# Reordered opening loads with a finer first weight group, deferred early work, and a column-split tail in the last down projection

A Trainium2 kernel in Tile, reviewed for correctness before it was run.

## The reference

~~~python
import math
import jax, jax.numpy as jnp
from jax import lax
import numpy as np
D_MODEL = 1024
BATCH = 1
SEQ = 256
DEPTH = 2
CHUNK = 64
HEAD_DIM = 64
H_A = 8
LEFT_CHUNKS = 8
REL_MAX = 256
H_B = 4
H_C = 8
H_IDX = 4
D_IDX = 64
TOPK_MAX = 256
H_X = 4
MEM_LEN = 256
D_FF = -(-8 * D_MODEL // (3 * 256)) * 256
QB = 128
ROPE_THETA = 10000.0
EPS = 1e-6
W_A = H_A * HEAD_DIM
W_B = H_B * 2 * HEAD_DIM
W_C = H_C * HEAD_DIM
IN_SPLITS = (W_A, W_A, W_A, W_B, W_B, W_B, W_C, W_C, W_C, H_IDX * D_IDX, D_IDX, H_IDX, 3 * D_MODEL)
N_IN = 3 * W_A + 3 * W_B + 3 * W_C + H_IDX * D_IDX + D_IDX + H_IDX + 3 * D_MODEL
REL_TABLE = CHUNK + REL_MAX
kernel_name = 'hybrid_chunk_causal_encoder'
def rmsnorm(x, g):
    x32 = x.astype(jnp.float32)
    y = x32 * lax.rsqrt(jnp.mean(x32 * x32, axis=-1, keepdims=True) + EPS)
    return y.astype(x.dtype) * g
def rope_tables(seq):
    pos = jnp.arange(seq, dtype=jnp.float32)
    inv = ROPE_THETA ** (-jnp.arange(0, HEAD_DIM, 2, dtype=jnp.float32) / HEAD_DIM)
    ang = pos[:, None] * inv[None, :]
    return jnp.cos(ang), jnp.sin(ang)
def apply_rope(x, cos, sin):
    extra = x.ndim - 3
    shp = (cos.shape[0],) + (1,) * extra + (cos.shape[1],)
    c = cos.reshape(shp).astype(x.dtype)
    s = sin.reshape(shp).astype(x.dtype)
    x1, x2 = jnp.split(x, 2, axis=-1)
    return jnp.concatenate([x1 * c - x2 * s, x2 * c + x1 * s], axis=-1)
def masked_softmax(scores, mask):
    return jax.nn.softmax(jnp.where(mask, scores.astype(jnp.float32), -jnp.inf), axis=-1)
def chunk_band_attention(q, k, v, rel_bias):
    b, s, h, d = q.shape
    nc = s // CHUNK
    band = LEFT_CHUNKS + 1
    pad = ((0, 0), (LEFT_CHUNKS * CHUNK, 0), (0, 0), (0, 0))
    kp = jnp.pad(k, pad)
    vp = jnp.pad(v, pad)
    i = jnp.arange(CHUNK)[:, None]
    j = jnp.arange(band * CHUNK)[None, :]
    rel = jnp.clip(LEFT_CHUNKS * CHUNK + i - j, -(CHUNK - 1), REL_MAX) + (CHUNK - 1)
    bias = rel_bias[:, rel].astype(jnp.float32)
    key_off = jnp.arange(band * CHUNK) // CHUNK - LEFT_CHUNKS
    scale = d ** -0.5
    def one_chunk(n):
        start = n * CHUNK
        qn = lax.dynamic_slice_in_dim(q, start, CHUNK, axis=1)
        kn = lax.dynamic_slice_in_dim(kp, start, band * CHUNK, axis=1)
        vn = lax.dynamic_slice_in_dim(vp, start, band * CHUNK, axis=1)
        sc = jnp.einsum('bqhd,bkhd->bhqk', qn, kn).astype(jnp.float32) * scale + bias[None]
        valid = (n + key_off >= 0)[None, None, None, :]
        p = masked_softmax(sc, valid).astype(v.dtype)
        return jnp.einsum('bhqk,bkhd->bqhd', p, vn)
    o = lax.map(one_chunk, jnp.arange(nc))
    return o.transpose(1, 0, 2, 3, 4).reshape(b, s, h * d)
def diff_attention(q, k, v, lam, lambda_init, subln):
    b, s, h, _, d = q.shape
    key_chunk = jnp.arange(s) // CHUNK
    scale = d ** -0.5
    def one_block(n):
        qn = lax.dynamic_slice_in_dim(q, n * QB, QB, axis=1)
        sc = jnp.einsum('bqhcd,bkhcd->bhcqk', qn, k).astype(jnp.float32) * scale
        q_chunk = (n * QB + jnp.arange(QB)) // CHUNK
        valid = key_chunk[None, :] <= q_chunk[:, None]
        p = masked_softmax(sc, valid)
        a = p[:, :, 0] - lam * p[:, :, 1]
        return jnp.einsum('bhqk,bkhe->bqhe', a.astype(v.dtype), v)
    o = lax.map(one_block, jnp.arange(s // QB))
    o = o.transpose(1, 0, 2, 3, 4).reshape(b, s, h, 2 * d)
    o = rmsnorm(o, subln) * (1.0 - lambda_init)
    return o.reshape(b, s, h * 2 * d)
def dsa_attention(q, k, v, q_idx, k_idx, w_idx, topk):
    b, s, h, d = q.shape
    key_pos = jnp.arange(s)
    gather = jax.vmap(lambda t, idx: t[idx])
    scale = d ** -0.5
    def one_chunk(n):
        start = n * CHUNK
        qn = lax.dynamic_slice_in_dim(q, start, CHUNK, axis=1)
        qi = lax.dynamic_slice_in_dim(q_idx, start, CHUNK, axis=1)
        wi = lax.dynamic_slice_in_dim(w_idx, start, CHUNK, axis=1).astype(jnp.float32)
        logits = jnp.einsum('bqhd,bsd->bqhs', qi, k_idx).astype(jnp.float32) * D_IDX ** -0.5
        score = jnp.einsum('bqhs,bqh->bqs', jax.nn.relu(logits), wi)
        admissible = key_pos < start + CHUNK
        score = jnp.where(admissible[None, None, :], score, -jnp.inf)
        vals, idx = lax.top_k(score, topk)
        valid = jnp.isfinite(vals)
        kg = gather(k, idx)
        vg = gather(v, idx)
        sc = jnp.einsum('bqhd,bqkhd->bhqk', qn, kg).astype(jnp.float32) * scale
        p = masked_softmax(sc, valid[:, None]).astype(v.dtype)
        return jnp.einsum('bhqk,bqkhd->bqhd', p, vg)
    o = lax.map(one_chunk, jnp.arange(s // CHUNK))
    return o.transpose(1, 0, 2, 3, 4).reshape(b, s, h * d)
def memory_cross_attention(hn, mem_n, w_q, w_kv, w_o):
    b, s, _ = hn.shape
    m = mem_n.shape[1]
    q = (hn @ w_q).reshape(b, s, H_X, HEAD_DIM)
    kv = (mem_n @ w_kv).reshape(b, m, 2, H_X, HEAD_DIM)
    sc = jnp.einsum('bqhd,bmhd->bhqm', q, kv[:, :, 0]).astype(jnp.float32) * HEAD_DIM ** -0.5
    p = jax.nn.softmax(sc, axis=-1).astype(hn.dtype)
    o = jnp.einsum('bhqm,bmhd->bqhd', p, kv[:, :, 1]).reshape(b, s, H_X * HEAD_DIM)
    return o @ w_o
def swiglu(hn, w_gu, w_down):
    g, u = jnp.split(hn @ w_gu, 2, axis=-1)
    return (jax.nn.silu(g) * u) @ w_down
def setup_inputs(seed: int = 0) -> dict:
    key = jax.random.key(seed)
    ks = jax.random.split(key, 20)
    def normal(k, shape, scale):
        return jax.random.normal(k, shape, jnp.float32) * scale
    def gain(k, shape):
        return 1.0 + normal(k, shape, 0.05)
    return {
        'x': normal(ks[0], (BATCH, SEQ, D_MODEL), 1.0),
        'mem': normal(ks[1], (BATCH, MEM_LEN, D_MODEL), 1.0),
        'norm_mix': gain(ks[2], (DEPTH, D_MODEL)),
        'w_in': normal(ks[3], (DEPTH, D_MODEL, N_IN), D_MODEL ** -0.5),
        'rel_bias_a': normal(ks[4], (DEPTH, H_A, REL_TABLE), 0.5),
        'lambda_vecs': normal(ks[5], (DEPTH, 4, HEAD_DIM), 0.1),
        'subln_b': gain(ks[6], (DEPTH, 2 * HEAD_DIM)),
        'w_up_a': normal(ks[7], (DEPTH, W_A, D_MODEL), W_A ** -0.5),
        'w_up_b': normal(ks[8], (DEPTH, W_B, D_MODEL), W_B ** -0.5),
        'w_up_c': normal(ks[9], (DEPTH, W_C, D_MODEL), W_C ** -0.5),
        'w_out': normal(ks[10], (DEPTH, D_MODEL, D_MODEL), D_MODEL ** -0.5),
        'norm_cross': gain(ks[11], (DEPTH, D_MODEL)),
        'w_q_x': normal(ks[12], (DEPTH, D_MODEL, H_X * HEAD_DIM), D_MODEL ** -0.5),
        'w_kv_x': normal(ks[13], (DEPTH, D_MODEL, 2 * H_X * HEAD_DIM), D_MODEL ** -0.5),
        'w_o_x': normal(ks[14], (DEPTH, H_X * HEAD_DIM, D_MODEL), (H_X * HEAD_DIM) ** -0.5),
        'norm_ffn': gain(ks[15], (DEPTH, D_MODEL)),
        'w_gu': normal(ks[16], (DEPTH, D_MODEL, 2 * D_FF), D_MODEL ** -0.5),
        'w_down': normal(ks[17], (DEPTH, D_FF, D_MODEL), D_FF ** -0.5),
        'mem_norm': gain(ks[18], (D_MODEL,)),
        'final_norm': gain(ks[19], (D_MODEL,)),
    }
def reference(x, mem, norm_mix, w_in, rel_bias_a, lambda_vecs, subln_b, w_up_a, w_up_b, w_up_c,
              w_out, norm_cross, w_q_x, w_kv_x, w_o_x, norm_ffn, w_gu, w_down, mem_norm, final_norm):
    b, s, _ = x.shape
    topk = min(TOPK_MAX, s // 4)
    cos, sin = rope_tables(s)
    offsets = [int(o) for o in np.cumsum(IN_SPLITS)[:-1]]
    mem_n = rmsnorm(mem, mem_norm)
    shp_a = (b, s, H_A, HEAD_DIM)
    shp_b = (b, s, H_B, 2, HEAD_DIM)
    shp_c = (b, s, H_C, HEAD_DIM)
    for l in range(DEPTH):
        xn = rmsnorm(x, norm_mix[l])
        (qa, ka, va, qb, kb, vb, qc, kc, vc, qi, ki, wi, gates) = jnp.split(xn @ w_in[l], offsets, axis=-1)
        o_a = chunk_band_attention(qa.reshape(shp_a), ka.reshape(shp_a), va.reshape(shp_a), rel_bias_a[l])
        lam_init = 0.8 - 0.6 * math.exp(-0.3 * l)
        lv = lambda_vecs[l].astype(jnp.float32)
        lam = jnp.exp(jnp.sum(lv[0] * lv[1])) - jnp.exp(jnp.sum(lv[2] * lv[3])) + lam_init
        o_b = diff_attention(apply_rope(qb.reshape(shp_b), cos, sin), apply_rope(kb.reshape(shp_b), cos, sin),
                             vb.reshape(b, s, H_B, 2 * HEAD_DIM), lam, lam_init, subln_b[l])
        o_c = dsa_attention(apply_rope(qc.reshape(shp_c), cos, sin), apply_rope(kc.reshape(shp_c), cos, sin),
                            vc.reshape(shp_c),
                            apply_rope(qi.reshape(b, s, H_IDX, D_IDX), cos, sin),
                            apply_rope(ki[:, :, None, :], cos, sin)[:, :, 0],
                            wi * H_IDX ** -0.5, topk)
        g = jax.nn.sigmoid(gates).reshape(b, s, 3, D_MODEL)
        y = (g[:, :, 0] * (o_a @ w_up_a[l]) + g[:, :, 1] * (o_b @ w_up_b[l])
             + g[:, :, 2] * (o_c @ w_up_c[l]))
        x = x + y @ w_out[l]
        x = x + memory_cross_attention(rmsnorm(x, norm_cross[l]), mem_n, w_q_x[l], w_kv_x[l], w_o_x[l])
        x = x + swiglu(rmsnorm(x, norm_ffn[l]), w_gu[l], w_down[l])
    return rmsnorm(x, final_norm)
_drawn_inputs = setup_inputs
def setup_inputs(seed=0):
    import zlib
    import numpy as np
    out = dict(_drawn_inputs(seed))
    spreads = {}
    factors = {'norm_cross': 5.987, 'mem_norm': 4.193}
    for name, (base, spread) in spreads.items():
        noise = np.random.default_rng([zlib.crc32(name.encode()), seed]).standard_normal(out[name].shape)
        drawn = base * np.exp(spread * noise) if base else spread * noise
        out[name] = __import__('jax').numpy.asarray(drawn.astype(out[name].dtype))
    for name, factor in factors.items():
        out[name] = (out[name] * factor).astype(out[name].dtype)
    return out
~~~

## The kernel before

This version passed the check below.

~~~python
import math
from collections import deque
from contextlib import ExitStack, nullcontext
import numpy as np
import concourse.bacc as bacc
import concourse.bass as bass
import concourse.tile as tile
from concourse import mybir
from concourse.masks import make_identity
F32 = mybir.dt.float32
F32R = mybir.dt.float32r
AF = mybir.ActivationFunctionType
ALU = mybir.AluOpType
AX = mybir.AxisListType
P = 128
D = 1024
DEPTH = 2
SEQ = 256
DFF = 2816
EPS = 1e-6
BIG = 1e30
PICKED = -float(2.0 ** 127)
NEVER = -1.5 * float(2.0 ** 127)
WBUFS = 9
X2BUFS = 4
T2K = 8
LAG = 5
NT_TAGS = ('sc', 'sc')
SC_TAGS = ('sc',), ('tp', 'sc')
URGENT = (60, 30)
FIRST = ("Cv", "idx", "Cq", "Ck"), ("idx", "Cq", "Ck", "Cv")
FIRST_STEPS = (1, 1, 2, 2, 2)
LAG_OF = {(l, name): i + 1 for l in range(DEPTH) for i, name in enumerate(FIRST[l])}
WARM = 5
RAWBUFS = 4
AHEAD = 1
RAW_AHEAD = 4
Q_A, K_A, V_A = 0, 512, 1024
Q_B, K_B, V_B = 1536, 2048, 2560
Q_C, K_C, V_C = 3072, 3584, 4096
IDX = 4608
GATES = 4932
class Group:
    def __init__(self, name, layer, src, rows, cols):
        self.name, self.layer, self.src = name, layer, src
        self.cols = cols
        self.n = sum(n for _, n in cols)
        self.kts = rows // P
        step = min(1024 // self.n, self.kts)
        self.steps = [min(step, self.kts - k) for k in range(0, self.kts, step)]
        if (name, layer) == (FIRST[0][0], 0):
            self.steps = FIRST_STEPS
        self.chunks = []
class Chunk:
    def __init__(self, group, kt0, nkt, off):
        self.group, self.kt0, self.nkt, self.off = group, kt0, nkt, off
def make_plan():
    groups, chunks = {}, []
    off = 0
    def add(name, layer, src, rows, *cols):
        nonlocal off
        g = Group(name, layer, src, rows, cols)
        groups[(layer, name)] = g
        for i, nkt in enumerate(g.steps):
            c = Chunk(g, sum(g.steps[:i]), nkt, off)
            c.index = len(chunks)
            off += P * nkt * g.n
            chunks.append(c)
            g.chunks.append(c)
    for l in range(DEPTH):
        for name in FIRST[l]:
            c, n = {"idx": (IDX, 324), "Cq": (Q_C, 512), "Ck": (K_C, 512), "Cv": (V_C, 512)}[name]
            add(name, l, "w_in", D, (c, n))
        for br, cols in (("B", (Q_B, K_B, V_B)), ("A", (Q_A, K_A, V_A))):
            for nm, c in zip("qkv", cols):
                add(br + nm, l, "w_in", D, (c, 512))
        for br, gi, up in (("C", 2, "w_up_c"), ("B", 1, "w_up_b"), ("A", 0, "w_up_a")):
            for h in range(2):
                add(f"g{br}{h}", l, "w_in", D, (GATES + gi * D + h * 512, 512))
            for h in range(2):
                add(f"u{br}{h}", l, up, 512, (h * 512, 512))
        for h in range(2):
            add(f"out{h}", l, "w_out", D, (h * 512, 512))
        add("mk", l, "w_kv_x", D, (0, 256))
        add("xq", l, "w_q_x", D, (0, 256))
        add("mv", l, "w_kv_x", D, (256, 256))
        for h in range(2):
            add(f"xo{h}", l, "w_o_x", 256, (h * 512, 512))
        for f in range(5):
            add(f"fg{f}", l, "w_gu", D, (f * 512, 512))
            add(f"fu{f}", l, "w_gu", D, (DFF + f * 512, 512))
        add("fgu", l, "w_gu", D, (2560, 256), (DFF + 2560, 256))
        for h in range(2):
            add(f"fd{h}", l, "w_down", DFF, (h * 512, 512))
    return groups, chunks, off
def body(nc, tc, a, out, ctx):
    groups, chunks, _ = make_plan()
    PS = bass.MemoryType.PSUM
    cst = ctx.enter_context(tc.tile_pool(name="cst", bufs=1))
    wp = ctx.enter_context(tc.tile_pool(name="wp", bufs=1))
    sb = ctx.enter_context(tc.tile_pool(name="sb", bufs=1))
    sm = ctx.enter_context(tc.tile_pool(name="sm", bufs=1))
    ps = ctx.enter_context(tc.tile_pool(name="ps", bufs=1, space=PS))
    V, S, T = nc.vector, nc.scalar, nc.tensor
    uid = [0]
    def nm(s):
        uid[0] += 1
        return f"{s}_{uid[0]}"
    def t2k(dtype=F32):
        return sb.tile([P, 512], dtype, name=nm("t"), tag="t2k", bufs=T2K)
    def small(n=8):
        return sm.tile([P, n], F32, name=nm("s"), tag=f"small{n}", bufs=24)
    def psum(tag):
        return ps.tile([P, 512], F32, name=nm(tag), tag=tag, bufs={"acc": 3, "tp": 3, "sc": 2}[tag])
    def heads(ap, n):
        return ap.rearrange("p (h d) -> p h d", h=n)
    xres = [[cst.tile([P, 512], F32, name=f"x{t}{h}") for h in range(2)] for t in range(2)]
    ctab = cst.tile([P, 312], F32, name="ctab")
    nc.scalar.dma_start(ctab[:, 0:56], a["ctab"][:, 0:56])
    nc.scalar.dma_start(ctab[:, 56:312], a["ctab"][:, 56:312])
    gT = ctab[:, 0:56]
    cos2 = [ctab[:, 56 + t * 64:120 + t * 64] for t in range(2)]
    sin2 = [ctab[:, 184 + t * 64:248 + t * 64] for t in range(2)]
    def load(dst, src):
        tc.keep_in_program_order(nc.sync.dma_start(dst, src))
    def load_T(src, t):
        halves = []
        for h in range(2):
            tl = t2k()
            load(tl, a[src][t, h])
            halves.append(tl)
        return halves
    def load_x(t):
        for h in range(2):
            load(xres[t][h], a["x"][t * P:(t + 1) * P, h * 512:(h + 1) * 512])
    warm = cst.tile([P, 2], F32, name="warm")
    V.memset(warm[:, 0:1], 0.0)
    busy = t2k()
    V.memset(busy[:, 0:256], 1.0)
    S.activation(warm[:, 1:2], warm[:, 0:1], AF.Exp)
    idle = psum("tp")
    for _ in range(WARM):
        T.matmul(idle[:, 0:256], busy[:, 0:P], busy[:, 0:256], start=True, stop=True)
    ident = cst.tile([P, P], F32, name="ident")
    make_identity(nc, ident)
    raws, splits = {}, {}
    raw_next, split_next = [0], [0]
    def load_raw(c):
        g = c.group
        r = wp.tile([P, 1024], F32, name=nm("wr"), tag="wr", bufs=RAWBUFS)
        n = c.nkt * g.n
        nc.sync.dma_start(r[:, :n], a["w"][c.off:c.off + P * n].rearrange("(p f) -> p f", p=P))
        raws[c.index] = r
    def split_chunk(i):
        c = chunks[i]
        n = c.nkt * c.group.n
        r = raws.pop(i)
        hi = wp.tile([P, 1024], F32R, name=nm("wh"), tag="wh", bufs=WBUFS)
        lo = wp.tile([P, 1024], F32R, name=nm("wl"), tag="wl", bufs=WBUFS)
        S.activation(hi[:, :n], r[:, :n], AF.Copy)
        V.tensor_tensor(lo[:, :n], r[:, :n], hi[:, :n].bitcast(F32), op=ALU.subtract)
        splits[i] = (hi, lo)
        split_next[0] = i + 1
    def ensure(index):
        while split_next[0] <= min(index + AHEAD, len(chunks) - 1):
            i = split_next[0]
            while raw_next[0] <= min(i + RAW_AHEAD - 1, len(chunks) - 1):
                load_raw(chunks[raw_next[0]])
                raw_next[0] += 1
            split_chunk(i)
    xT_in = [t2k() for _ in range(4)]
    for i, parts in enumerate(((0, 1), (1, 2), (2, 4), (4, 6))):
        for b in range(*parts):
            if b % 2 == 0 and b + 1 < parts[1]:
                load(xT_in[b // 2], a["xT"][b // 2])
            elif b % 2 == 0 or parts == (1, 2):
                o = b % 2 * 256
                load(xT_in[b // 2][:, o:o + 256], a["xT"][b // 2][:, o:o + 256])
        load_raw(chunks[i])
    load(xT_in[3], a["xT"][3])
    raw_next[0] = 4
    load_x(0)
    load_x(1)
    mhalf = cst.tile([P, 8], F32, name="mhalf")
    nc.gpsimd.memset(mhalf, -0.5)
    cmask = cst.tile([P, 256], F32, name="cmask")
    nc.gpsimd.memset(cmask, 0.0)
    nc.gpsimd.memset(cmask[0:64, 192:256], -BIG)
    def line():
        before = []
        def add(ins):
            if before:
                tc.add_manual_dep(ins.ins, before[-1].ins.name,
                                  mybir.DependencyInfo(mybir.DependencyClass.NoSync, mybir.DependencyReason.DATA),
                                  reason="line")
            before.append(ins)
            return ins
        return add
    def split(hi, lo, src, scale=None):
        if scale is None:
            S.activation(hi, src, AF.Copy)
            V.tensor_tensor(lo, src, hi.bitcast(F32), op=ALU.subtract)
        else:
            S.activation(hi, src, AF.Copy, scale=scale)
            V.scalar_tensor_tensor(lo, src, scale, hi.bitcast(F32), op0=ALU.mult, op1=ALU.subtract)
    def trans4(src, n=4, tag="tp"):
        tp = psum(tag)
        for i in range(n):
            T.transpose(tp[:, i * P:(i + 1) * P], src[:, i * P:(i + 1) * P], ident)
        return tp
    class Lhs:
        def __init__(self):
            self.blocks = []
        def add(self, hi, lo, n):
            for i in range(n):
                self.blocks.append((hi[:, i * P:(i + 1) * P], lo[:, i * P:(i + 1) * P]))
    def split_tiles(t, tag, bufs):
        return (sb.tile([P, 512], F32R, name=nm("xh"), tag=f"{tag}{t}", bufs=bufs),
                sb.tile([P, 512], F32R, name=nm("xl"), tag=f"{tag}{t}", bufs=bufs))
    def normed_T(t, halves, gvec, alloc=None):
        lhs = Lhs()
        for h in range(2):
            src = halves[h]() if callable(halves[h]) else halves[h]
            hi, lo = (alloc(F32R), alloc(F32R)) if alloc else split_tiles(t, "x2_", X2BUFS)
            for i in range(4):
                seg = slice(i * P, (i + 1) * P)
                g = gT[:, gvec * 8 + h * 4 + i:gvec * 8 + h * 4 + i + 1]
                S.activation(hi[:, seg], src[:, seg], AF.Copy, scale=g)
                V.scalar_tensor_tensor(lo[:, seg], src[:, seg], g, hi[:, seg].bitcast(F32),
                                       op0=ALU.mult, op1=ALU.subtract)
            lhs.add(hi, lo, 4)
        return lhs
    def x_T(t):
        return [lambda h=h: trans4(xres[t][h], 4, NT_TAGS[h]) for h in range(2)]
    def square_half(ssq, h, src):
        junk = t2k()
        S.activation(junk, src, AF.Square, scale=1.0 / 32.0, accum_out=ssq[:, h:h + 1])
    def make_rstd(ssq):
        ms, r = small(), small()
        V.scalar_tensor_tensor(ms[:, 0:1], ssq[:, 0:1], EPS, ssq[:, 1:2], op0=ALU.add, op1=ALU.add)
        nc.gpsimd.tensor_tensor(r[:, 0:1], ms[:, 0:1], mhalf[:, 0:1], op=ALU.pow)
        return r
    def scaled(r, f):
        o = small()
        V.tensor_scalar(o[:, 0:1], r[:, 0:1], f, None, op0=ALU.mult)
        return o
    def rope(dst, src, nh, rs, t):
        tmp = t2k()
        d3, s3, t3 = heads(dst, nh), heads(src, nh), heads(tmp[:, :nh * 64], nh)
        cb = cos2[t].unsqueeze(1).to_broadcast([P, nh, 64])
        V.scalar_tensor_tensor(t3[:, :, 0:32], s3[:, :, 32:64], rs[:, 0:1],
                               sin2[t][:, 0:32].unsqueeze(1).to_broadcast([P, nh, 32]), op0=ALU.mult, op1=ALU.mult)
        V.scalar_tensor_tensor(t3[:, :, 32:64], s3[:, :, 0:32], rs[:, 0:1],
                               sin2[t][:, 32:64].unsqueeze(1).to_broadcast([P, nh, 32]), op0=ALU.mult, op1=ALU.mult)
        V.scalar_tensor_tensor(d3, s3, rs[:, 0:1], cb, op0=ALU.mult, op1=ALU.mult)
        V.tensor_tensor(dst, dst, tmp[:, :nh * 64], op=ALU.add)
    def urgent(t):
        return tc.high_priority(offset=URGENT[t]) if URGENT[t] else nullcontext()
    first = [Lhs(), Lhs()]
    for p in range(4):
        hi, lo = split_tiles(p // 2, "x2_", X2BUFS)
        for b in (2 * p, 2 * p + 1):
            seg = slice(b % 2 * 256, b % 2 * 256 + 256)
            g = gT[:, b:b + 1]
            S.activation(hi[:, seg], xT_in[p][:, seg], AF.Copy, scale=g)
            V.scalar_tensor_tensor(lo[:, seg], xT_in[p][:, seg], g, hi[:, seg].bitcast(F32),
                                   op0=ALU.mult, op1=ALU.subtract)
            if b < 2:
                split_chunk(b)
        for b in range(2):
            for t in range(2):
                o = b * 256 + t * P
                first[t].blocks.append((hi[:, o:o + P], lo[:, o:o + P]))
    shared = [dict() for _ in range(DEPTH)]
    rsm = [None, None]
    def program(t):
        bg = deque()
        later = deque()
        def bg_step():
            for _ in range(len(later)):
                later.popleft()()
            while bg:
                try:
                    next(bg[0])
                    return
                except StopIteration:
                    bg.popleft()
        def defer(act):
            later.append(lambda: later.append(act))
        def flush(gen):
            while later:
                later.popleft()()
            while gen in bg:
                bg_step()
        def s2(dtype=F32):
            return sb.tile([P, 512], dtype, name=nm("m"), tag=f"m{t}", bufs=11)
        def mm(g, pairs):
            for c in g.chunks:
                yield
                ensure(c.index)
                hi, lo = splits[c.index]
                for lhs, acc in pairs:
                    for j in range(c.nkt):
                        kt = c.kt0 + j
                        xh, xl = lhs.blocks[kt]
                        wh, wl = hi[:, j * g.n:(j + 1) * g.n], lo[:, j * g.n:(j + 1) * g.n]
                        o = acc[:, :g.n]
                        T.matmul(o, xh, wh, start=kt == 0, stop=False)
                        T.matmul(o, xh, wl, start=False, stop=False)
                        T.matmul(o, xl, wh, start=False, stop=kt == g.kts - 1)
                bg_step()
        def skip(g):
            for c in g.chunks:
                yield
                bg_step()
        nkb = t + 1
        nk = nkb * P
        hpu = 512 // nk
        def scores(qT, kTs, pairs, tag="sc"):
            banks = [psum(tag), psum(tag)]
            for j, b in enumerate(pairs):
                for kb in range(nkb):
                    for half, sc in enumerate(banks):
                        o = half * 64
                        T.matmul(sc[:, j * nk + kb * P:j * nk + (kb + 1) * P], qT[o:o + 64, b * P:(b + 1) * P],
                                 kTs[kb](o, b), start=True, stop=True)
            return banks
        def blocks_of(tl):
            return lambda o, b: tl[o:o + 64, b * P:(b + 1) * P]
        def softmax_parts(sc, add_of, hs):
            e, nmax, ssum = t2k(), small(), small()
            for j, h in enumerate(hs):
                seg = slice(j * nk, (j + 1) * nk)
                V.tensor_tensor_reduce(out=e[:, seg], in0=sc[:, seg], in1=add_of(h), scale=-1.0, scalar=3e38,
                                       op0=ALU.add, op1=ALU.min, accum_out=nmax[:, j:j + 1])
            for j, h in enumerate(hs):
                seg = slice(j * nk, (j + 1) * nk)
                S.activation(e[:, seg], e[:, seg], AF.Exp, scale=-1.0, bias=nmax[:, j:j + 1],
                             accum_out=ssum[:, j:j + 1])
            return e, ssum
        def turn_over(e):
            S.copy(e, trans4(e))
            return [e[:, i * P:(i + 1) * P] for i in range(4)]
        def pv(eT, vs, hs, nblk):
            o = psum("tp")
            for j, h in enumerate(hs):
                for kb in range(nblk):
                    T.matmul(o[:, j * P:(j + 1) * P], eT[j * nblk + kb],
                             vs[kb][:, h * P:(h + 1) * P], start=kb == 0, stop=kb == nblk - 1)
            return o
        def pv_T(eTs, vs, pairs, nblk):
            in_line = line()
            o = psum("tp")
            with tc.high_priority(offset=150):
                for j, b in reversed(list(enumerate(pairs))):
                    for half in (1, 0):
                        c = (2 * b + half) * 64
                        for kb in reversed(range(nblk)):
                            in_line(T.matmul(o[half * 64:half * 64 + 64, j * P:(j + 1) * P], vs[kb][:, c:c + 64],
                                             eTs[half][j * nblk + kb], start=kb == nblk - 1, stop=kb == 0))
            return o
        def normalise(e, ssum, n, w):
            r = small()
            V.reciprocal(r[:, :n], ssum[:, :n])
            for j in range(n):
                V.tensor_scalar(e[:, j * w:(j + 1) * w], e[:, j * w:(j + 1) * w], r[:, j:j + 1], None, op0=ALU.mult)
        def attn_heads(qT, kTs, vs, add_of):
            turned = [[], []]
            units = [list(range(u * hpu, (u + 1) * hpu)) for u in range(4 // hpu)]
            banks = [scores(qT, kTs, pairs, tag) for pairs, tag in zip(units, SC_TAGS[t])]
            es = []
            for pairs, bank in zip(units, banks):
                es.append([softmax_parts(bank[half], add_of, [2 * b + half for b in pairs]) for half in range(2)])
                yield
            for both in es:
                for e, ssum in both:
                    normalise(e, ssum, hpu, nk)
                yield
                for half in range(2):
                    turned[half] += turn_over(both[half][0])
                    yield
            o = pv_T(turned, vs, range(4), nkb)
            S.copy(qT, o)
            yield
        def attn_A(l, qT):
            st = shared[l]
            bias = st["bias"]
            lo = 1 - t
            def add_of(h):
                return bias[:, h * 256 + lo * P:(h + 1) * 256]
            yield from attn_heads(qT, [blocks_of(st[("kA", k)]) for k in range(nkb)], [st[("vA", k)] for k in range(nkb)], add_of)
        def attn_C(l, qT, qiT, kiTs, wi):
            st = shared[l]
            work = sb.tile([P, 256], F32, name=nm("work"), tag=f"work{t}", bufs=1)
            hpi = min(hpu, 2)
            for u in range(2 // hpi):
                pairs = list(range(u * hpi, (u + 1) * hpi))
                banks = scores(qiT, [lambda o, b, k=k: k[o:o + 64, :] for k in kiTs], pairs)
                rls = []
                for half in range(2):
                    rl = t2k()
                    S.activation(rl[:, :hpi * nk], banks[half][:, :hpi * nk], AF.Relu)
                    rls.append(rl)
                for j, b in enumerate(pairs):
                    for half in range(2):
                        h = 2 * b + half
                        seg = rls[half][:, j * nk:(j + 1) * nk]
                        if h == 0:
                            V.tensor_scalar(work[:, :nk], seg, wi[:, 0:1], None, op0=ALU.mult)
                        else:
                            V.scalar_tensor_tensor(work[:, :nk], seg, wi[:, h:h + 1], work[:, :nk],
                                                   op0=ALU.mult, op1=ALU.add)
                yield
            V.memset(work[0:64, nk - 64:nk], NEVER)
            for _ in range(8):
                m8 = small()
                V.max(out=m8, in_=work[:, :nk])
                V.match_replace(out=work[:, :nk], in_to_replace=m8, in_values=work[:, :nk], imm_value=PICKED)
                yield
            V.tensor_scalar(work[:, :nk], work[:, :nk], PICKED, -BIG, op0=ALU.not_equal, op1=ALU.mult)
            yield from attn_heads(qT, [blocks_of(st[("kC", k)]) for k in range(nkb)], [st[("vC", k)] for k in range(nkb)],
                                  lambda h: work[:, :nk])
        def attn_B(l, qT):
            st = shared[l]
            kTs = [blocks_of(st[("kB", k)]) for k in range(nkb)]
            vs = [st[("vB", k)] for k in range(nkb)]
            ssq = small()
            units = [list(range(u * hpu, (u + 1) * hpu)) for u in range(4 // hpu)]
            banks = [scores(qT, kTs, hs, tag) for hs, tag in zip(units, SC_TAGS[t])]
            parts = []
            for hs, bank in zip(units, banks):
                parts.append([softmax_parts(bank[m], lambda h: cmask[:, 256 - nk:256], hs) for m in range(2)])
                yield
            for u, hs in enumerate(units):
                (e1, s1), (e2, s2_) = parts[u]
                r1, r2 = small(), small()
                V.reciprocal(r1[:, :hpu], s1[:, :hpu])
                V.reciprocal(r2[:, :hpu], s2_[:, :hpu])
                V.tensor_scalar(r2[:, :hpu], r2[:, :hpu], st["nlam"], None, op0=ALU.mult)
                for j in range(hpu):
                    seg = slice(j * nk, (j + 1) * nk)
                    V.tensor_scalar(e2[:, seg], e2[:, seg], r2[:, j:j + 1], None, op0=ALU.mult)
                    V.scalar_tensor_tensor(e1[:, seg], e1[:, seg], r1[:, j:j + 1], e2[:, seg],
                                           op0=ALU.mult, op1=ALU.add)
                yield
                eT = turn_over(e1)
                yield
                o = pv(eT, vs, hs, nkb)
                junk = t2k()
                for j, h in enumerate(hs):
                    S.activation(junk[:, j * P:(j + 1) * P], o[:, j * P:(j + 1) * P], AF.Square,
                                 scale=1.0 / math.sqrt(128.0), accum_out=ssq[:, h:h + 1])
                S.copy(qT[:, u * hpu * P:(u + 1) * hpu * P], o[:, :hpu * P])
                yield
            ms, r = small(), small()
            V.tensor_scalar(ms[:, 0:4], ssq[:, 0:4], EPS, None, op0=ALU.add)
            nc.gpsimd.tensor_tensor(r[:, 0:4], ms[:, 0:4], mhalf[:, 0:4], op=ALU.pow)
            for h in range(4):
                V.scalar_tensor_tensor(qT[:, h * P:(h + 1) * P], qT[:, h * P:(h + 1) * P], r[:, h:h + 1], st["subln"],
                                       op0=ALU.mult, op1=ALU.mult)
            yield
        def o_T(o, br):
            src = trans4(o) if br == "B" else o
            hi, lo = split_tiles(t, "o2_", 2)
            split(hi, lo, src)
            lhs = Lhs()
            lhs.add(hi, lo, 4)
            return lhs
        def residual(h, acc):
            with urgent(t):
                V.tensor_tensor(xres[t][h], xres[t][h], acc, op=ALU.add)
        def next_norm(gvec):
            with urgent(t):
                lhs = normed_T(t, x_T(t), gvec)
            ssq = small()
            for h in range(2):
                square_half(ssq, h, xres[t][h])
            return lhs, make_rstd(ssq)
        for l in range(DEPTH):
            st = shared[l]
            G = {name: g for (gl, name), g in groups.items() if gl == l}
            if l == 0:
                xn = first[t]
            else:
                xn, rs = next_norm(l * 3)
                rs8 = scaled(rs, 0.125)
                rsh = scaled(rs, 0.5)
            def constants():
                lam_init = 0.8 - 0.6 * math.exp(-0.3 * l)
                lv, d1, d2 = t2k(), small(), small()
                load(lv[:, 0:256], a["lam"][l])
                l3 = heads(lv[:, 0:256], 4)
                V.tensor_tensor(l3[:, 0, :], l3[:, 0, :], l3[:, 1, :], op=ALU.mult)
                V.tensor_tensor(l3[:, 1, :], l3[:, 2, :], l3[:, 3, :], op=ALU.mult)
                V.tensor_reduce(d1[:, 0:2], l3[:, 0:2, :], axis=AX.X, op=ALU.add)
                S.activation(d1[:, 0:2], d1[:, 0:2], AF.Exp)
                nlam = cst.tile([P, 1], F32, name=f"nlam{l}")
                V.scalar_tensor_tensor(nlam, d1[:, 1:2], -lam_init, d1[:, 0:1], op0=ALU.add, op1=ALU.subtract)
                st["nlam"] = nlam
                sl = cst.tile([P, P], F32, name=f"subln{l}")
                load(sl, a["subln"][l])
                V.tensor_scalar(sl, sl, 1.0 - lam_init, None, op0=ALU.mult)
                st["subln"] = sl
                bias = sb.tile([P, 2048], F32, name=nm("bias"), tag="bias", bufs=1)
                load(bias, a["bias"][l])
                V.memset(bias[0:64].rearrange("p (h k) -> p h k", h=8)[:, :, 192:256], -BIG)
                st["bias"] = bias
            qkiT = sb.tile([P, 384], F32, name=nm("qkiT"), tag=f"qki{t}", bufs=1)
            st[("kI", t)] = qkiT[:, 256:384]
            wi = small()
            def indexer(acc):
                qi, ki = t2k(), t2k()
                rope(qi[:, :256], acc[:, :256], 4, rs8, t)
                rope(ki[:, :64], acc[:, 256:320], 1, rs, t)
                V.tensor_copy(ki[:, 64:128], ki[:, 0:64])
                V.tensor_scalar(wi[:, 0:4], acc[:, 320:324], rs[:, 0:1], 0.5, op0=ALU.mult, op1=ALU.mult)
                def turn_idx():
                    tp = psum("tp")
                    for i in range(2):
                        T.transpose(tp[:, i * P:(i + 1) * P], qi[:, i * P:(i + 1) * P], ident)
                    T.transpose(tp[:, 256:384], ki[:, 0:128], ident)
                    S.copy(qkiT, tp[:, 0:384])
                defer(turn_idx)
            branches = {}
            for br in "CBA":
                if br == "B" and t == 0:
                    constants()
                ts_ = {}
                for name in FIRST[l] if br == "C" else [br + x for x in "qkv"]:
                    acc = psum("acc")
                    for i, _ in enumerate(mm(G[name], [(xn, acc)])):
                        if l == 0 and name == FIRST[0][0] and i == 3:
                            ssq = small()
                            for h in range(2):
                                square_half(ssq, h, xres[t][h])
                            rs = make_rstd(ssq)
                            rs8 = scaled(rs, 0.125)
                            rsh = scaled(rs, 0.5)
                        yield
                    if name == "idx":
                        indexer(acc)
                        continue
                    nme = name[1]
                    dst = s2()
                    if nme == "v":
                        S.activation(dst, acc, AF.Copy, scale=rs[:, 0:1])
                    else:
                        r_ = rs8 if nme == "q" else rs
                        tok = t2k()
                        if br == "A":
                            S.activation(tok, acc, AF.Copy, scale=r_[:, 0:1])
                        else:
                            rope(tok, acc, 8, r_, t)
                        def turn(tok=tok, dst=dst):
                            S.copy(dst, trans4(tok))
                        defer(turn)
                    ts_[nme] = dst
                    if nme != "q":
                        st[(nme + br, t)] = dst
                if br == "C":
                    gen = attn_C(l, ts_["q"], qkiT[:, 0:256], [st[("kI", k)] for k in range(nkb)], wi)
                elif br == "B":
                    gen = attn_B(l, ts_["q"])
                else:
                    gen = attn_A(l, ts_["q"])
                branches[br] = (gen, ts_["q"])
                defer(lambda gen=gen: bg.append(gen))
            y = None
            for br in "CBA":
                gts = []
                for h in range(2):
                    acc = psum("acc")
                    yield from mm(G[f"g{br}{h}"], [(xn, acc)])
                    g_ = s2()
                    S.activation(g_, acc, AF.Tanh, scale=rsh[:, 0:1])
                    gts.append(g_)
                gen, o = branches[br]
                flush(gen)
                with urgent(t):
                    oT = o_T(o, br)
                for h in range(2):
                    acc = psum("acc")
                    yield from mm(G[f"u{br}{h}"], [(oT, acc)])
                    with urgent(t) if br == "A" else nullcontext():
                        V.scalar_tensor_tensor(gts[h], gts[h], 1.0, acc, op0=ALU.add, op1=ALU.mult)
                        if br != "C":
                            V.tensor_tensor(y[h], y[h], gts[h], op=ALU.add)
                if br == "C":
                    y = gts
            yT = Lhs()
            with urgent(t):
                for h in range(2):
                    tp = trans4(y[h])
                    hi, lo = split_tiles(t, "x2_", X2BUFS)
                    split(hi, lo, tp, 0.5)
                    yT.add(hi, lo, 4)
            if t == 0:
                memT = []
                for m in range(2):
                    if l == 0:
                        sq = small()
                        for h in range(2):
                            tl = t2k()
                            load(tl, a["mem"][m * P:(m + 1) * P, h * 512:(h + 1) * 512])
                            square_half(sq, h, tl)
                        rm = make_rstd(sq)
                        keep = cst.tile([P, 1], F32, name=f"rsm{m}")
                        V.tensor_copy(keep, rm[:, 0:1])
                        rsm[m] = keep
                    mh = load_T("memT", m)
                    memT.append(normed_T(m, mh, 6, s2))
            for h in range(2):
                acc = psum("acc")
                yield from mm(G[f"out{h}"], [(yT, acc)])
                residual(h, acc)
            xc, rs = next_norm(l * 3 + 1)
            rs8 = scaled(rs, 0.125)
            if t == 0:
                kxT = sb.tile([P, 512], F32, name=nm("kxT"), tag="kxT", bufs=1)
                st["kxT"] = kxT
                accs = [psum("acc"), psum("acc")]
                yield from mm(G["mk"], list(zip(memT, accs)))
                for m in range(2):
                    tok = t2k()
                    S.activation(tok[:, :256], accs[m][:, :256], AF.Copy, scale=rsm[m])
                    tp = trans4(tok, 2)
                    S.copy(heads(kxT, 2)[:, :, m * P:(m + 1) * P], heads(tp[:, :256], 2))
            else:
                yield from skip(G["mk"])
            kxT = st["kxT"]
            acc = psum("acc")
            yield from mm(G["xq"], [(xc, acc)])
            with urgent(t):
                qx, qxT = t2k(), t2k()
                S.activation(qx[:, :256], acc[:, :256], AF.Copy, scale=rs8[:, 0:1])
                tp = trans4(qx, 2)
                S.copy(qxT[:, :256], tp[:, :256])
                banks = [psum("sc"), psum("sc")]
                for half in range(2):
                    for b in range(2):
                        o = half * 64
                        T.matmul(banks[half][:, b * 256:(b + 1) * 256], qxT[o:o + 64, b * P:(b + 1) * P],
                                 kxT[o:o + 64, b * 256:(b + 1) * 256], start=True, stop=True)
                es = []
                for half in range(2):
                    sc = banks[half]
                    nmax, ssum = small(), small()
                    V.tensor_reduce(nmax[:, 0:2], heads(sc, 2), axis=AX.X, op=ALU.max, negate=True)
                    e = s2()
                    for j in range(2):
                        S.activation(e[:, j * 256:(j + 1) * 256], sc[:, j * 256:(j + 1) * 256], AF.Exp,
                                     bias=nmax[:, j:j + 1], accum_out=ssum[:, j:j + 1])
                    normalise(e, ssum, 2, 256)
                    es.append(e)
            if t == 0:
                vx = sb.tile([P, 512], F32, name=nm("vx"), tag="vx", bufs=1)
                st["vx"] = vx
                accs = [psum("acc"), psum("acc")]
                yield from mm(G["mv"], list(zip(memT, accs)))
                for m in range(2):
                    S.activation(vx[:, m * 256:(m + 1) * 256], accs[m][:, :256], AF.Copy, scale=rsm[m])
            else:
                yield from skip(G["mv"])
            vx = st["vx"]
            with urgent(t):
                eTs = [turn_over(e) for e in es]
                tp = pv_T(eTs, [vx[:, 0:256], vx[:, 256:512]], [0, 1], 2)
                hi, lo = split_tiles(t, "o2_", 2)
                split(hi[:, :256], lo[:, :256], tp[:, :256])
            oxT = Lhs()
            oxT.add(hi, lo, 2)
            for h in range(2):
                acc = psum("acc")
                yield from mm(G[f"xo{h}"], [(oxT, acc)])
                residual(h, acc)
            xf, rs = next_norm(l * 3 + 2)
            rsh = scaled(rs, 0.5)
            rr2 = small()
            V.tensor_tensor(rr2[:, 0:1], rs[:, 0:1], rsh[:, 0:1], op=ALU.mult)
            hT = Lhs()
            for f in range(6):
                th, hh = t2k(), t2k()
                n = 512 if f < 5 else 256
                if f < 5:
                    ga = psum("acc")
                    yield from mm(G[f"fg{f}"], [(xf, ga)])
                    S.activation(th, ga, AF.Tanh, scale=rsh[:, 0:1])
                    V.scalar_tensor_tensor(th, th, 1.0, ga, op0=ALU.add, op1=ALU.mult)
                    ua = psum("acc")
                    yield from mm(G[f"fu{f}"], [(xf, ua)])
                else:
                    ga = psum("acc")
                    yield from mm(G["fgu"], [(xf, ga)])
                    S.activation(th[:, :n], ga[:, :n], AF.Tanh, scale=rsh[:, 0:1])
                    V.scalar_tensor_tensor(th[:, :n], th[:, :n], 1.0, ga[:, :n], op0=ALU.add, op1=ALU.mult)
                    ua = ga[:, n:2 * n]
                V.scalar_tensor_tensor(hh[:, :n], th[:, :n], rr2[:, 0:1], ua[:, :n], op0=ALU.mult, op1=ALU.mult)
                tp = trans4(hh, n // P)
                if f < 5:
                    hi, lo = s2(F32R), s2(F32R)
                else:
                    both = s2(F32R)
                    hi, lo = both[:, 0:256], both[:, 256:512]
                split(hi[:, :n], lo[:, :n], tp[:, :n])
                hT.add(hi, lo, n // P)
            ssq = small()
            xg = []
            if l == DEPTH - 1 and t == 0:
                st["gfin"] = sb.tile([P, 2048], F32, name=nm("gfin"), tag="bias", bufs=1)
                load(st["gfin"][:, 0:D], a["gfin"])
            for h in range(2):
                acc = psum("acc")
                yield from mm(G[f"fd{h}"], [(hT, acc)])
                residual(h, acc)
                if l == DEPTH - 1:
                    square_half(ssq, h, xres[t][h])
                    xg.append(t2k())
                    V.tensor_tensor(xg[h], xres[t][h], shared[l]["gfin"][:, h * 512:(h + 1) * 512], op=ALU.mult)
        rs = make_rstd(ssq)
        S.activation(xg[0], xg[0], AF.Copy, scale=rs[:, 0:1])
        V.tensor_scalar(xg[1], xg[1], rs[:, 0:1], None, op0=ALU.mult)
        for h, eng in enumerate((nc.scalar, nc.sync)):
            eng.dma_start(out[t * P:(t + 1) * P, h * 512:(h + 1) * 512], xg[h])
    progs = [program(0), program(1)]
    live = [True, True]
    def advance(i):
        if live[i]:
            try:
                next(progs[i])
            except StopIteration:
                live[i] = False
    advance(0)
    done = 0
    for i, c in enumerate(chunks):
        advance(0)
        while done + LAG_OF.get((c.group.layer, c.group.name), LAG) <= i:
            advance(1)
            done += 1
    while live[1]:
        advance(1)
def kernel(**inputs):
    from concourse.bass_utils import run_bass_kernel_spmd as _run
    inp = {k: np.asarray(v) for k, v in inputs.items()}
    groups, chunks, total = make_plan()
    w = np.empty(total, np.float32)
    for g in groups.values():
        src = inp[g.src][g.layer]
        m = np.concatenate([src[:, c:c + n] for c, n in g.cols], axis=1).reshape(g.kts, P, g.n)
        for c in g.chunks:
            w[c.off:c.off + P * c.nkt * g.n] = m[c.kt0:c.kt0 + c.nkt].transpose(1, 0, 2).reshape(-1)
    gains = []
    for l in range(DEPTH):
        gains += [inp["norm_mix"][l], inp["norm_cross"][l], inp["norm_ffn"][l]]
    gains.append(inp["mem_norm"])
    gT = np.concatenate([g.reshape(8, P).T for g in gains], axis=1)
    pos = np.arange(SEQ, dtype=np.float32)
    inv = np.float32(10000.0) ** (-np.arange(0, 64, 2, dtype=np.float32) / np.float32(64))
    ang = (pos[:, None] * inv[None, :]).astype(np.float32)
    cos, sin = np.cos(ang), np.sin(ang)
    qi = np.arange(P)[:, None]
    kj = np.arange(P)[None, :]
    near = np.clip(qi - kj, -63, 256) + 63
    far = np.clip(qi + P - kj, -63, 256) + 63
    table = inp["rel_bias_a"]
    bias = np.stack([table[:, :, far], table[:, :, near]], axis=2)
    bias = bias.transpose(0, 3, 1, 2, 4).reshape(DEPTH, P, 2048)
    def feature_major(v):
        return v.reshape(2, P, 2, 4, P).transpose(0, 2, 4, 3, 1).reshape(2, 2, P, 512)
    arrays = {
        "x": inp["x"].reshape(SEQ, D),
        "xT": inp["x"].reshape(2, P, 4, 2, P).transpose(2, 4, 3, 0, 1).reshape(4, P, 512),
        "memT": feature_major(inp["mem"]),
        "mem": inp["mem"].reshape(SEQ, D),
        "w": w,
        "ctab": np.concatenate([gT] + [np.concatenate([u[t * P:(t + 1) * P], v[t * P:(t + 1) * P]], axis=1)
                                       for u, v in ((cos, cos), (-sin, sin)) for t in range(2)], axis=1),
        "bias": bias,
        "lam": np.broadcast_to(inp["lambda_vecs"].reshape(DEPTH, 1, 256), (DEPTH, P, 256)),
        "subln": np.broadcast_to(inp["subln_b"].reshape(DEPTH, 1, P), (DEPTH, P, P)),
        "gfin": np.broadcast_to(inp["final_norm"].reshape(1, D), (P, D)),
    }
    arrays = {k + "_dram": np.ascontiguousarray(v) for k, v in arrays.items()}
    nc = bacc.Bacc("TRN2", target_bir_lowering=False, num_devices=1)
    a = {k[:-5]: nc.dram_tensor(k, v.shape, mybir.dt.from_np(v.dtype), kind="ExternalInput").ap()
         for k, v in arrays.items()}
    out = nc.dram_tensor("out_0_dram", (SEQ, D), F32, kind="ExternalOutput").ap()
    with tile.TileContext(nc) as tc, ExitStack() as ctx:
        body(nc, tc, a, out, ctx)
    r = _run(nc, [arrays], core_ids=[0])
    return r.results[0]["out_0_dram"].reshape(1, SEQ, D)
~~~

## The change

The change aims to start the tensor engine sooner and shorten the tail. The first weight group is cut into smaller chunks whose raw copies borrow slots from the `m0`/`m1` tags, more weight chunks are queued up front, and the rope tables load last on the sync queue. The first projection accumulates in a `tp` bank, its evacuation is deferred one step, and the layer-0 indexer transposes wait longer. In the second token tile, the last two chunks of the final down projection run as two 256-column halves, so residual add, square sum and gain of one half overlap the matmuls of the other.

~~~diff
--- before.py
+++ after.py
@@ -28,13 +28,14 @@
 NT_TAGS = ('sc', 'sc')
 SC_TAGS = ('sc',), ('tp', 'sc')
 URGENT = (60, 30)
 FIRST = ("Cv", "idx", "Cq", "Ck"), ("idx", "Cq", "Ck", "Cv")
-FIRST_STEPS = (1, 1, 2, 2, 2)
+FIRST_STEPS = (1, 1, 1, 1, 2, 2)
 LAG_OF = {(l, name): i + 1 for l in range(DEPTH) for i, name in enumerate(FIRST[l])}
 WARM = 5
 RAWBUFS = 4
 AHEAD = 1
+LATE = 2
 RAW_AHEAD = 4
 Q_A, K_A, V_A = 0, 512, 1024
 Q_B, K_B, V_B = 1536, 2048, 2560
 Q_C, K_C, V_C = 3072, 3584, 4096
@@ -116,9 +117,8 @@
         return ap.rearrange("p (h d) -> p h d", h=n)
     xres = [[cst.tile([P, 512], F32, name=f"x{t}{h}") for h in range(2)] for t in range(2)]
     ctab = cst.tile([P, 312], F32, name="ctab")
     nc.scalar.dma_start(ctab[:, 0:56], a["ctab"][:, 0:56])
-    nc.scalar.dma_start(ctab[:, 56:312], a["ctab"][:, 56:312])
     gT = ctab[:, 0:56]
     cos2 = [ctab[:, 56 + t * 64:120 + t * 64] for t in range(2)]
     sin2 = [ctab[:, 184 + t * 64:248 + t * 64] for t in range(2)]
     def load(dst, src):
@@ -146,10 +146,13 @@
     raws, splits = {}, {}
     raw_next, split_next = [0], [0]
     def load_raw(c):
         g = c.group
-        r = wp.tile([P, 1024], F32, name=nm("wr"), tag="wr", bufs=RAWBUFS)
         n = c.nkt * g.n
+        if c.index < 4:
+            r = sb.tile([P, 512], F32, name=nm("m"), tag=f"m{c.index % 2}", bufs=11)
+        else:
+            r = wp.tile([P, 1024], F32, name=nm("wr"), tag="wr", bufs=RAWBUFS)
         nc.sync.dma_start(r[:, :n], a["w"][c.off:c.off + P * n].rearrange("(p f) -> p f", p=P))
         raws[c.index] = r
     def split_chunk(i):
         c = chunks[i]
@@ -168,20 +171,25 @@
                 load_raw(chunks[raw_next[0]])
                 raw_next[0] += 1
             split_chunk(i)
     xT_in = [t2k() for _ in range(4)]
-    for i, parts in enumerate(((0, 1), (1, 2), (2, 4), (4, 6))):
-        for b in range(*parts):
-            if b % 2 == 0 and b + 1 < parts[1]:
-                load(xT_in[b // 2], a["xT"][b // 2])
-            elif b % 2 == 0 or parts == (1, 2):
-                o = b % 2 * 256
-                load(xT_in[b // 2][:, o:o + 256], a["xT"][b // 2][:, o:o + 256])
-        load_raw(chunks[i])
-    load(xT_in[3], a["xT"][3])
-    raw_next[0] = 4
+    load_raw(chunks[0])
+    for o in (0, 256):
+        load(xT_in[0][:, o:o + 256], a["xT"][0][:, o:o + 256])
+    load_raw(chunks[1])
+    load(xT_in[1], a["xT"][1])
+    load_raw(chunks[2])
+    load_raw(chunks[3])
+    for i in range(2, 4):
+        load(xT_in[i], a["xT"][i])
+        load_raw(chunks[i + 2])
+    load_raw(chunks[6])
+    load_raw(chunks[7])
     load_x(0)
+    load_raw(chunks[8])
     load_x(1)
+    load(ctab[:, 56:312], a["ctab"][:, 56:312])
+    raw_next[0] = 9
     mhalf = cst.tile([P, 8], F32, name="mhalf")
     nc.gpsimd.memset(mhalf, -0.5)
     cmask = cst.tile([P, 256], F32, name="cmask")
     nc.gpsimd.memset(cmask, 0.0)
@@ -284,31 +292,32 @@
                     next(bg[0])
                     return
                 except StopIteration:
                     bg.popleft()
-        def defer(act):
-            later.append(lambda: later.append(act))
+        def defer(act, n=1):
+            later.append((lambda: defer(act, n - 1)) if n else act)
         def flush(gen):
             while later:
                 later.popleft()()
             while gen in bg:
                 bg_step()
         def s2(dtype=F32):
             return sb.tile([P, 512], dtype, name=nm("m"), tag=f"m{t}", bufs=11)
-        def mm(g, pairs):
-            for c in g.chunks:
+        def products(g, c, lhs, acc, cols, start, stop):
+            hi, lo = splits[c.index]
+            for j in range(c.nkt):
+                xh, xl = lhs.blocks[c.kt0 + j]
+                seg = slice(j * g.n + cols.start, j * g.n + cols.stop)
+                T.matmul(acc, xh, hi[:, seg], start=start and j == 0, stop=False)
+                T.matmul(acc, xh, lo[:, seg], start=False, stop=False)
+                T.matmul(acc, xl, hi[:, seg], start=False, stop=stop and j == c.nkt - 1)
+        def mm(g, pairs, part=slice(None)):
+            cs = g.chunks[part]
+            for i, c in enumerate(cs):
                 yield
                 ensure(c.index)
-                hi, lo = splits[c.index]
                 for lhs, acc in pairs:
-                    for j in range(c.nkt):
-                        kt = c.kt0 + j
-                        xh, xl = lhs.blocks[kt]
-                        wh, wl = hi[:, j * g.n:(j + 1) * g.n], lo[:, j * g.n:(j + 1) * g.n]
-                        o = acc[:, :g.n]
-                        T.matmul(o, xh, wh, start=kt == 0, stop=False)
-                        T.matmul(o, xh, wl, start=False, stop=False)
-                        T.matmul(o, xl, wh, start=False, stop=kt == g.kts - 1)
+                    products(g, c, lhs, acc[:, :g.n], slice(0, g.n), i == 0, i == len(cs) - 1)
                 bg_step()
         def skip(g):
             for c in g.chunks:
                 yield
@@ -519,18 +528,19 @@
                     for i in range(2):
                         T.transpose(tp[:, i * P:(i + 1) * P], qi[:, i * P:(i + 1) * P], ident)
                     T.transpose(tp[:, 256:384], ki[:, 0:128], ident)
                     S.copy(qkiT, tp[:, 0:384])
-                defer(turn_idx)
+                defer(turn_idx, 3 if l == 0 else 1)
             branches = {}
             for br in "CBA":
                 if br == "B" and t == 0:
                     constants()
                 ts_ = {}
                 for name in FIRST[l] if br == "C" else [br + x for x in "qkv"]:
-                    acc = psum("acc")
+                    begin = l == 0 and name == FIRST[0][0]
+                    acc = psum("tp" if begin else "acc")
                     for i, _ in enumerate(mm(G[name], [(xn, acc)])):
-                        if l == 0 and name == FIRST[0][0] and i == 3:
+                        if begin and i == 5:
                             ssq = small()
                             for h in range(2):
                                 square_half(ssq, h, xres[t][h])
                             rs = make_rstd(ssq)
@@ -542,9 +552,14 @@
                         continue
                     nme = name[1]
                     dst = s2()
                     if nme == "v":
-                        S.activation(dst, acc, AF.Copy, scale=rs[:, 0:1])
+                        def take(dst=dst, acc=acc, rs=rs):
+                            S.activation(dst, acc, AF.Copy, scale=rs[:, 0:1])
+                        if begin:
+                            later.append(take)
+                        else:
+                            take()
                     else:
                         r_ = rs8 if nme == "q" else rs
                         tok = t2k()
                         if br == "A":
@@ -703,20 +718,45 @@
                     hi, lo = both[:, 0:256], both[:, 256:512]
                 split(hi[:, :n], lo[:, :n], tp[:, :n])
                 hT.add(hi, lo, n // P)
             ssq = small()
-            xg = []
+            xg, junk = [], t2k() if l == DEPTH - 1 else None
             if l == DEPTH - 1 and t == 0:
                 st["gfin"] = sb.tile([P, 2048], F32, name=nm("gfin"), tag="bias", bufs=1)
                 load(st["gfin"][:, 0:D], a["gfin"])
             for h in range(2):
                 acc = psum("acc")
-                yield from mm(G[f"fd{h}"], [(hT, acc)])
+                g = G[f"fd{h}"]
+                if l < DEPTH - 1:
+                    yield from mm(g, [(hT, acc)])
+                    residual(h, acc)
+                    continue
+                xg.append(t2k())
+                gfin = shared[l]["gfin"][:, h * 512:(h + 1) * 512]
+                def finish(cols, i, acc):
+                    V.tensor_tensor(xres[t][h][:, cols], xres[t][h][:, cols], acc, op=ALU.add)
+                    S.activation(junk[:, cols], xres[t][h][:, cols], AF.Square, scale=1.0 / 32.0,
+                                 accum_out=ssq[:, i:i + 1])
+                    V.tensor_tensor(xg[h][:, cols], xres[t][h][:, cols], gfin[:, cols], op=ALU.mult)
+                if t == 0 or h == 0:
+                    yield from mm(g, [(hT, acc)])
+                    finish(slice(0, 512), h, acc)
+                    continue
+                yield from mm(g, [(hT, acc)], slice(0, -LATE))
                 residual(h, acc)
-                if l == DEPTH - 1:
-                    square_half(ssq, h, xres[t][h])
-                    xg.append(t2k())
-                    V.tensor_tensor(xg[h], xres[t][h], shared[l]["gfin"][:, h * 512:(h + 1) * 512], op=ALU.mult)
+                cs = g.chunks[-LATE:]
+                for _ in cs:
+                    yield
+                    ensure(cs[-1].index)
+                for q in range(2):
+                    cols = slice(q * 256, q * 256 + 256)
+                    part = psum("acc")
+                    for i, c in enumerate(cs):
+                        products(g, c, hT, part[:, 0:256], cols, i == 0, i == LATE - 1)
+                    finish(cols, h + q, part[:, 0:256])
+        if t == 1:
+            V.tensor_tensor(ssq[:, 1:2], ssq[:, 0:1], ssq[:, 1:2], op=ALU.add)
+            ssq = ssq[:, 1:3]
         rs = make_rstd(ssq)
         S.activation(xg[0], xg[0], AF.Copy, scale=rs[:, 0:1])
         V.tensor_scalar(xg[1], xg[1], rs[:, 0:1], None, op0=ALU.mult)
         for h, eng in enumerate((nc.scalar, nc.sync)):
~~~

## The check

The check is the build for the chip, then a run in the instruction-level simulator with its race detector on. The run must end, and the outputs must be finite and agree with the reference within bounds. The ways it can end:

A. it passes
B. a data race: two accesses to the same memory (SBUF, PSUM or DRAM) that nothing orders, a PSUM bank conflict among them
C. a semaphore race: a wait that different increments can meet, or an increment or clear that is not ordered with a wait and can change what the wait sees
D. deadlock or hang: instructions wait on each other for ever, whether the build finds the cycle, the simulator stops, or the run times out
E. NaN or inf turns up in an output or on the way
F. wrong values: finite, but they differ from the reference by more than the check allows
G. a read of memory that was never written or still holds another tile's data, or an access out of bounds
H. the build refuses the kernel: no space, an operand or instruction that the hardware rules do not allow, or a check of the builder such as low-precision accumulation
I. the chip stops the program with an error

## The review, before the run

**Raw weight slots (least trusted).** `FIRST_STEPS = (1, 1, 1, 1, 2, 2)` sums to 8, equal to `kts`. Cv is therefore chunks 0–5, idx is 6–8 (3, 3 and 2 k-tiles of 324 columns) and Cq starts at 9. Chunks 0–3 hold 512 columns and fit the `[P, 512]` tiles of `m0`/`m1`. Chunks 4–8 use `wr`, which makes five tiles on `RAWBUFS = 4`. The DMA of chunk 8 therefore needs chunk 4's slot, and chunk 4 is split later in the code, at `ensure(3)`.

That is a slot wait against program order, so a cycle must be looked for. The split of chunk 4 needs its own DMA, issued earlier, and a `wh`/`wl` slot (the fifth of 9). It reads neither `xres` nor `ctab`. Even if `load_x(1)` and the late `ctab` load queue behind chunk 8, nothing in split 4 waits for them. Other ready work may be scheduled past the blocked DMA, so there is no cycle.

`raw_next[0] = 9` matches the loads made. `ensure` first loads chunk 9 when splitting chunk 6, after split 5 has released a slot. Every `raws.pop(i)` finds its entry.

**m0/m1.** Two raw tiles per tag are written first and released by splits 0–3, before any `s2()` tile is first written. Eleven slots still suffice.

**xT and ctab.** All four `xT_in` tiles are fully loaded. `ctab[:, 56:312]` is written before every `rope` in program order, and the two `ctab` writes are disjoint.

**PSUM `tp`.** There are three slots for `idle`, Cv of tile 0 and Cv of tile 1. `idle` ends with the warm-up. `take` frees each Cv bank at the first `bg_step` of idx: tile 0 at i = 6, tile 1 at i = 10. The next `tp` tile is tile 0's `turn_idx`, at chunk 12. All 512 columns are written, and `start` falls only on the first product.

**Deferred closures.** `take` binds `dst`, `acc` and `rs` as defaults. `rs` is set at `i == 5`, the yield before the last of six Cv chunks. `defer(turn_idx, 3)` runs at chunk 12, while `attn_C` enters `bg` at chunk 18. `qkiT` and `vC` are therefore written before they are read, for both tiles. The default `n=1` behaves as the old `defer` did, and `flush` still drains nested lambdas. Holding `qi` and `ki` longer keeps `t2k` below eight.

**mm/products.** The k order is unchanged, and `start`/`stop` now follow the position in `cs`. A full group gives the same flags as before.

**Final tail.** `fd1` has 11 chunks. Tile 1 runs nine into `acc` and adds them with `residual`. It then yields twice, keeping 11 yields, and runs two chunks per half. Tile 0 is ahead, so all splits exist. `wh` needs about seven live slots of nine, and no newer chunk competes at the end. `acc`, `part` for q=0 and `part` for q=1 use the three `acc` slots. DVE reads one bank while PE writes another.

`seg` selects the right 256 columns within each k-tile. `finish` is called within its own iteration, so the captured `h` and `gfin` are right. `gfin` is created by tile 0 at least five chunks earlier.

`ssq` for tile 1 uses columns 0, 1 and 2 (`h + q`). Column 1 becomes 0+1, and `ssq[:, 1:3]` gives `make_rstd` both addends. Tile 0 keeps columns 0 and 1. No column is read unwritten.

`junk` plus two `xg` per tile is six of eight `t2k` slots. `junk` is rewritten in disjoint or ordered pieces.

**Numerics.** Layer-0 sums keep their order, so the top-k choice should not move. Only the final rounding of tile 1 differs.

**Space.** No new tag or larger tile is introduced.

Chances: A 0.88, B 0.02, C 0.005, D 0.045, E 0.005, F 0.02, G 0.01, H 0.01, I 0.005.

Forecast: A

## The result

The version passed the check. It also gave the right result on a Trainium2 chip.

## Which parts matter

Each of these was run through the same check:

- the change without its part at lines 120 to 152 (from `nc.scalar.dma_start(ctab[:, 56:312], a["ctab"][:, 56:312])`) of the kernel before: passed the check
- the change without its part at lines 530 to 546 (from `acc = psum("acc")`) of the kernel before: passed the check

## Why

**Five `wr` loads on four slots.** `load_raw(chunks[8])` writes the fifth `wr` tile while `RAWBUFS = 4`, so it must wait for the slot of chunk 4. In code order the waiter comes first. The release is `split_chunk(4)`, reached later from the `ensure` call for chunk 3.

This is not a cycle, because split 4 needs nothing that waits for the waiter. It reads chunk 4's raw tile, loaded earlier, and takes the fifth of nine `wh`/`wl` slots. The first reader of `xres` is `square_half` under `begin and i == 5`. That yield follows the work of chunk 4, so splits 4 and 5 are already written in the code. `rope`, the first reader of the late `ctab` columns, comes later still.

The first run with a part left out decides how much the borrowed slots matter. Without the part at lines 120 to 152, all nine early loads use `wr`, so chunks 4 to 8 wait for splits 0 to 4. It passed. Borrowing `m0`/`m1` slots and dropping the early table load are therefore not needed for a correct build. A slip that could have closed a cycle is to load chunk 4 behind chunks 5 to 8: its load would then wait for one of their splits, and the `wh` tiles of those splits are first written after that of split 4 (not run).

**The load counter.** `raw_next[0] = 9` equals the number of loads made. `ensure` next loads chunk 9 when it splits chunk 6. A smaller value would load chunks again and use more `wr` slots. A larger one would leave `raws.pop(i)` without its entry (not run).

**The deferred copy out of `tp`.** Tile 0's `take` runs in the `bg_step` of chunk 6. Tile 1 follows `LAG_OF`, so its chunk 6 falls at i = 10. The next user of `tp` is tile 0's `turn_idx` at chunk 12. Up to then the code makes three `tp` tiles, `idle` and the two Cv sums, one for each slot. `take` binds `rs=rs`, which is set at the sixth yield; a test for `i == 6` would never be true with six chunks, and `rs` would be unbound. The second run, without the part at lines 530 to 546, uses an `acc` bank, `i == 3` and an immediate copy. It passed, so that part is not needed for correctness either.

**The longer delay of `turn_idx`.** `defer(act, 3)` passes through three lambdas and acts at the fourth `bg_step`, which is chunk 12. `attn_C` is appended to `bg` at chunk 18, after `qkiT`, `dst` of Cv and both turned tiles are written.

**The split tail.** `fd1` has 22 k-tiles in 11 chunks. Nine go into `acc` and two into each `part`. `products` derives its flags from the position in `cs`, so each of the three sums has one start and one stop. Had the old `start=kt == 0` stayed, the first matmul into `part` would have had no start. By the Trainium skill's page "PSUM — Partial Sum Buffer", it would then add to old data wherever the written bit was set (not run).

The three square sums go to column 0 through `h` and to columns 1 and 2 through `h + q`. The line `V.tensor_tensor(ssq[:, 1:2], ssq[:, 0:1], ssq[:, 1:2], op=ALU.add)` folds column 0 into column 1 before `make_rstd` adds columns 1 and 2. Using `h` for both halves would have lost the sum of one quarter of the row and left column 2, which `make_rstd` reads, unwritten (not run).

**Not settled.** No run isolates the tail, the load order or the delay of three steps. Their safety rests on the counts above and on the pass of the whole.

## On a chip

A simulator pass alone leaves open how the chip itself runs the split tail; the Trainium skill's page "PSUM — Partial Sum Buffer" says that a collision raises an error and can return wrong data. Here the stated run on a Trainium2 chip gave the right result, which closes this for that run but says nothing about the speed sought.

## The review in hindsight

The forecast was right, and the deciding step was the fifth `wr` tile: the review placed the wait of chunk 8 against the later release and found that "nothing in split 4 waits for them". The run with the part at lines 120 to 152 left out supports this, since more waits of the same kind also pass.

The counts for `take` at i = 6 and i = 10, `turn_idx` at chunk 12, `attn_C` at chunk 18 and the three `ssq` columns hold when counted again.

This sentence, among others, stood without a count: "Holding `qi` and `ki` longer keeps `t2k` below eight." Tile 1's `qi` and `ki` are held from i = 12 to i = 18. In that span tile 0 adds one `tok` at a time, short-lived `tmp` and `lv` tiles, and at chunk 18 two `rl` tiles, so about six slots are in use at most. The claim holds, but the delay was changed here and the count belonged in the text.

## What to carry to other kernels

When loads are issued further ahead than a tag has slots, find the later code that frees each slot and check that neither its reads nor its own slots need the waiting load or anything placed behind it. A wait of that kind is not by itself a deadlock, as the run with nine early tiles on four slots shows. When an accumulation group is cut into parts that each have a PSUM bank of their own, derive the start and stop flags from the position within each part, and count the columns of every partial sum up to the place where they are added.
